# A change to a kernel

A Trainium2 kernel in Tile. Each change is traced through the code before it is run; then its result is given, and at the end why.

## The inputs

From the reference program:

~~~python
D_MODEL = 2048
BATCH = 1
SEQ = 256
DEPTH = 1
N_MIXERS = 3
HEAD_DIM = 64
N_HEADS = D_MODEL // HEAD_DIM
BRANCH = N_HEADS * HEAD_DIM
N_KV_A = N_HEADS // 8
KV_A = N_KV_A * HEAD_DIM
WINDOW = 128
BLOCK = 128
NORM_EPS = 1e-6
NEG = -1e30
A_COLS = BRANCH + 2 * KV_A + BRANCH
B_COLS = 4 * BRANCH
C_COLS = 4 * BRANCH + N_HEADS
CHUNK = 64
Q_BLOCK = 128
EPS = 1e-6
NEG_INF = -1e30
MLA_HEADS = 16
MLA_Q_RANK = 768
MLA_KV_RANK = 512
MLA_NOPE = 128
MLA_ROPE = 64
MLA_V = 128
MLA_QK = MLA_NOPE + MLA_ROPE
ROPE_THETA = 10000.0
DIFF_HEADS = 8
DIFF_HEAD_DIM = 128
DIFF_V = 2 * DIFF_HEAD_DIM
N_BRANCH = 2
MLA_MIX = MLA_HEADS * MLA_V
DIFF_MIX = DIFF_HEADS * DIFF_V
D_FF = -(-8 * D_MODEL // (3 * 256)) * 256
IN_SIZES = (MLA_Q_RANK, MLA_KV_RANK, MLA_ROPE,
            DIFF_HEADS * 2 * DIFF_HEAD_DIM, DIFF_HEADS * 2 * DIFF_HEAD_DIM, DIFF_MIX,
            N_BRANCH * D_MODEL)
D_IN = sum(IN_SIZES)
_drawn_inputs = setup_inputs
def setup_inputs(seed=0):
    out = dict(first_inputs(seed))
    for name, value in second_inputs(seed + 1).items():
        if name != "x":
            out[name + "_2"] = value
    return out
def setup_inputs(seed=0):
    import zlib
    import numpy as np
    out = dict(_drawn_inputs(seed))
    spreads = {}
    factors = {'g_post': 3.282,
     'attn_norm_g_2': 4.602,
     'b_gate_2': 25.136,
     'q_norm_g_2': 8.0,
     'kv_norm_g_2': 8.0,
     'lambda_k2_2': 7.221,
     'diff_norm_g_2': 28.549,
     'ffn_norm_g_2': 5.144,
     'final_norm_g_2': 7.875}
    for name, (base, spread) in spreads.items():
        noise = np.random.default_rng([zlib.crc32(name.encode()), seed]).standard_normal(out[name].shape)
        drawn = base * np.exp(spread * noise) if base else spread * noise
        out[name] = __import__('jax').numpy.asarray(drawn.astype(out[name].dtype))
    for name, factor in factors.items():
        out[name] = (out[name] * factor).astype(out[name].dtype)
    return out
~~~

## The kernel

This version passes the check below. Lines that stand in the diff are not repeated here, as marked.

~~~python
import math
from contextlib import ExitStack
import numpy as np
import concourse.bass as bass
import concourse.tile as tile
from concourse import mybir
from concourse._compat import with_exitstack
F32 = mybir.dt.float32
F32R = mybir.dt.float32r
AF = mybir.ActivationFunctionType
ALU = mybir.AluOpType
P = 128
S = 256
D = 2048
KD = D // P
DFF = 5632
KF = DFF // P
EPS = 1e-6
BIG = 3.0e38
CH = 16
HALF = 8
N_TILES = 5440
N_CHUNK = N_TILES // CH
G_PRE, G_POST, G_ATTN, G_Q, G_KV, G_FFN, B_GATE, G_DIFF, N_COLS = 0, 16, 32, 48, 54, 58, 74, 106, 108
C_ID, C_ROT, C_COS, C_SIN, C_DA, C_DM, C_DD, N_CST = 0, 128, 256, 512, 768, 1152, 1536, 1920
# ... lines 26 to 62 stand in the diff
        self.active = []
        self.count = 0
        self.ticks = 0
        self.every = 8
        self.apart = 2
    def add(self, work):
        self.queue.append(work)
    def tiles(self, n):
        self.count += n
        if self.count >= self.every:
            self.count = 0
            self.tick()
    def tick(self):
        self.ticks += 1
        for u in self.active:
            if self.ticks - u[1] >= self.apart:
                break
        else:
            if not self.queue:
                return
            u = [self.queue.pop(0), 0]
            self.active.append(u)
        u[1] = self.ticks
        if next(u[0], self) is self:
            self.active.remove(u)
    def drain(self):
        while self.queue or self.active:
            self.tick()
@with_exitstack
def block_kernel(ctx, tc, order, w, xt, cols, bc, fg, cst, out):
    nc = tc.nc
    const = ctx.enter_context(tc.tile_pool(name="const", bufs=1))
    up = ctx.enter_context(tc.tile_pool(name="units", bufs=1))
    raw = ctx.enter_context(tc.tile_pool(name="raw", bufs=3))
    split = ctx.enter_context(tc.tile_pool(name="split", bufs=4))
    small = ctx.enter_context(tc.tile_pool(name="small", bufs=1))
    psum = ctx.enter_context(tc.tile_pool(name="psum", bufs=1, space=bass.MemoryType.PSUM))
    W = Weights(tc, w, raw, split)
    between = Interleave()
    def unit(name, dt=F32):
        return up.tile([P, 512], dt, name=name, tag="u", bufs=NU)
    def sm(name, n=4):
# ... lines 105 to 129 stand in the diff
    nc.vector.memset(mhalf, -0.5)
    def gcol(base, i):
        return colt[:, base + i:base + i + 1]
# ... lines 133 to 144 stand in the diff
            self.i = 0
            self.acc = None
        def add(self, src):
            self.i += 1
            self.last = unit("sq")[:, 0:src.shape[-1]]
            nc.scalar.activation(out=self.last, in_=src, func=AF.Square)
            if self.acc is None:
                self.acc = self.last
            elif self.i < self.n:
                tt(self.acc, self.acc, self.last, ALU.add)
        def sums(self):
            ps = bank("t")
            ops = [(tb, p[:, o + tb * P:o + tb * P + P])
                   for p in (self.acc, self.last) for o in range(0, p.shape[-1], S) for tb in range(2)]
            for j, (tb, a) in enumerate(ops):
# ... lines 160 to 182 stand in the diff
        mm(ps[:, 0:S], lo, hl[:, 0:S], False, last)
        between.tiles(1)
    def gemm(name, m, acts):
        ps = bank("g")
        n = len(acts)
        for k in range(n):
            tile3(ps, name, k * P, m * P, acts[k], k == 0, k == n - 1)
        return ps
    def gemm4(name, ms, acts):
        pp = [bank("g"), bank("g"), bank("s"), bank("s")]
        n = len(acts)
        for k in range(n):
# ... lines 195 to 200 stand in the diff
        for j in range(4, n):
            yield j, gemm(name, m0 + j, acts)
    def nat3(o, hl, tb, hi, lo, first, last):
        xh = hl[:, tb * P:tb * P + P]
        xl = hl[:, S + tb * P:S + tb * P + P]
        mm(o, xh, hi, first, False)
        mm(o, xh, lo, False, False)
        mm(o, xl, hi, False, last)
    def gemm_nat(name, col, acts):
        pp = [bank("g") for _ in range(2)]
        n = len(acts)
        for k in range(n):
            hi, lo = W.take(name, k * P, col, 4)
            for tb in range(2):
                nat3(pp[tb], acts[k], tb, hi, lo, k == 0, k == n - 1)
            between.tiles(4)
        return pp
    def total(o, ps):
        nc.scalar.copy(out=o, in_=ps[:, S:])
        tt(o, o, ps[:, 0:S], ALU.add)
    def scaled(o, ps, rb):
        total(o, ps)
        tt(o, o, rb, ALU.mult)
    def scores(parts, ps):
        n = len(parts)
        for j, (q, k) in enumerate(parts):
            mm(ps[:, 0:P], q[:, 0:P], k[:, 0:P], j == 0, False)
        for j, (q, k) in enumerate(parts):
            mm(ps[:, P:384], q[:, P:S], k[:, 0:S], False, j == n - 1)
    def exps(ps, table, scale, negmax, sums, init):
        t = unit("prob")[:, 0:384]
        for qb, (a, b) in enumerate(((0, P), (P, 384))):
            nc.vector.tensor_tensor_reduce(out=t[:, a:b], in0=ps[:, a:b], in1=table[:, a:b], scale=-scale,
                                           scalar=init, op0=ALU.add, op1=ALU.min,
                                           accum_out=negmax[:, qb:qb + 1])
        for qb, (a, b) in enumerate(((0, P), (P, 384))):
# ... lines 237 to 258 stand in the diff
        for j in range(2):
            tile3(ps_k[j], "in_a", k * P, D + j * P, h[k], k == 0, k == KD - 1)
# ... lines 261 to 280 stand in the diff
        negmax, sums, t = sm("negmax"), sm("sums"), sm("tiny")
        p = []
        for e in range(2):
            ps = bank("s")
            rng = slice(64 * e, 64 * e + 64)
            scores([(q[rng], k_a[rng, kt * S:kt * S + S])], ps)
            slope = 2.0 ** (-8.0 * (heads[e] + 1) / 32)
            bias = unit("bias")[:, 0:384]
            nc.scalar.activation(out=bias, in_=tab_a, func=AF.Copy, scale=8.0 * slope)
            p.append(exps(ps, bias, 0.125, negmax[:, 2 * e:2 * e + 2], sums[:, 2 * e:2 * e + 2],
                          negsink[:, heads[e]:heads[e] + 1]))
        for e in range(2):
            nc.vector.tensor_scalar(out=t[:, 2 * e:2 * e + 2], in0=negmax[:, 2 * e:2 * e + 2],
                                    scalar1=sinks[:, heads[e]:heads[e] + 1], scalar2=None, op0=ALU.add)
        nc.scalar.activation(out=t, in_=t, func=AF.Exp)
        rec = sm("rec")
        tt(rec, t, sums, ALU.add)
        nc.vector.reciprocal(out=rec, in_=rec)
        for e in range(2):
            nc.scalar.activation(out=p[e][:, 0:P], in_=p[e][:, 0:P], func=AF.Copy, scale=rec[:, 2 * e:2 * e + 1])
# ... lines 301 to 307 stand in the diff
        for e in range(2):
            mm(ps[64 * e:64 * e + 64, 0:S], vs[2 * e], pts[e][:, 0:S], True, False)
# ... lines 310 to 325 stand in the diff
        nc.vector.scalar_tensor_tensor(out=z, in0=z, scalar=0.5, in1=half(o_a[j // 2], j), op0=ALU.mult, op1=ALU.mult)
        split_scaled(z, None, hl)
        g.append(hl)
    for j in range(16):
        ps = gemm("in_a", 20 + j, h)
        if j % 2 == 0:
            z2, th2 = unit("z"), unit("th")
        z, th = half(z2, j), half(th2, j)
# ... lines 334 to 363 stand in the diff
    rot_m = unit("rot_m")
# ... lines 365 to 392 stand in the diff
        acts = []
        for m, ps in banks:
            t = unit("c")[:, 0:S]
            total(t, ps)
            sq.add(t)
            hl = unit(f"c{gbase}_{m}", F32R)
            split_scaled(t, gcol(gbase, m), hl)
            acts.append(hl)
# ... lines 401 to 406 stand in the diff
        ps = bank("t")
        mm(ps[:, 0:S], rot, a, True, True)
        b = unit("rope_t")[:, 0:S]
# ... lines 410 to 432 stand in the diff
        scores([(qn, kn), (qr[rng], kr[rng])], ps)
        p = exps(ps, tab_m, scale_m, negmax, sums, BIG)
        nc.vector.reciprocal(out=rec[:, 0:2], in_=sums[:, 0:2])
        nc.scalar.activation(out=p[:, 0:P], in_=p[:, 0:P], func=AF.Copy, scale=rec[:, 0:1])
        nc.vector.tensor_scalar(out=p[:, P:384], in0=p[:, P:384], scalar1=rec[:, 1:2], scalar2=None, op0=ALU.mult)
        yield
        pt = transposed(p)
        yield
        ps = bank("t")
        mm(ps[:, 0:S], v[0], pt[:, 0:S], True, False)
# ... lines 443 to 457 stand in the diff
            ps = gemm("uk", 4 * u + i, ckv)
            if i % 2 == 0:
                kn.append(unit("k_n"))
            scaled(half(kn[-1], i), ps, rb_kv)
        pp = gemm_nat("uv", u * 512, ckv)
        v = []
        for tb in range(2):
            t = unit("v_m")
            nc.scalar.activation(out=t, in_=pp[tb], func=AF.Copy, scale=r_kv[:, tb:tb + 1])
# ... lines 467 to 477 stand in the diff
            if i % 2 == 0:
                qn.append(unit("q_n"))
            scaled(half(qn[-1], i), ps, rb_q)
            between.add(attend_m(4 * u + i, half(qn[-1], i), half(qr, i // 2), half(kn[i // 2], i),
                                 [t[:, i * P:i * P + P] for t in v]))
    y_d = [None] * 16
    scale_d = 1.0 / math.sqrt(128.0)
    g_d = const.tile([P, 2], F32, name="g_d")
    nc.vector.tensor_scalar(out=g_d, in0=colt[:, G_DIFF:G_DIFF + 2], scalar1=0.8, scalar2=None, op0=ALU.mult)
    tab_d = unit("tab_d")[:, 0:384]
    nc.scalar.dma_start(out=tab_d, in_=cst[:, C_DD:C_DD + 384])
    def attend_d(head, q, k, v):
        negmax, sums, rec = sm("negmax"), sm("sums"), sm("rec")
        slope = 2.0 ** -(head + 1)
        bias = unit("bias")[:, 0:384]
        nc.scalar.activation(out=bias, in_=tab_d, func=AF.Copy, scale=slope / scale_d)
        p = []
        for m in range(2):
            ps = bank("s")
            scores([(half(q, m), half(k, m))], ps)
            p.append(exps(ps, bias, scale_d, negmax[:, 2 * m:2 * m + 2], sums[:, 2 * m:2 * m + 2], BIG))
        nc.vector.reciprocal(out=rec, in_=sums)
        nc.vector.tensor_scalar(out=rec[:, 2:4], in0=rec[:, 2:4], scalar1=neglam, scalar2=None, op0=ALU.mult)
        for qb, (a, b) in enumerate(((0, P), (P, 384))):
            nc.scalar.activation(out=p[1][:, a:b], in_=p[1][:, a:b], func=AF.Copy, scale=rec[:, 2 + qb:3 + qb])
            nc.vector.scalar_tensor_tensor(out=p[0][:, a:b], in0=p[0][:, a:b], scalar=rec[:, qb:qb + 1],
                                           in1=p[1][:, a:b], op0=ALU.mult, op1=ALU.add)
        yield
        pt = transposed(p[0])
        yield
        ps = bank("t")
        mm(ps[:, 0:S], pt[:, 0:P], v[0], True, False)
        mm(ps[:, S:], pt[:, P:S], v[0], False, False)
        mm(ps[:, S:], pt[:, S:384], v[1], False, True)
        o = unit("o_d")
        ms = sm("ms_d", 2)
        for qb in range(2):
            nc.scalar.activation(out=half(o, qb), in_=half(ps, qb), func=AF.Square, accum_out=ms[:, qb:qb + 1])
        r = rstd(ms, S)
        for qb in range(2):
            nc.vector.tensor_scalar(out=half(o, qb), in0=half(ps, qb), scalar1=r[:, qb:qb + 1], scalar2=None,
                                    op0=ALU.mult)
        yield
        ps = bank("t")
        for dt in range(2):
            for qb in range(2):
                nc.tensor.transpose(out=ps[:, dt * S + qb * P:dt * S + qb * P + P],
                                    in_=o[:, qb * S + dt * P:qb * S + dt * P + P], identity=ident)
        for dt in range(2):
            y_d[2 * head + dt] = unit(f"y_d{2 * head + dt}", F32R)
            split_scaled(half(ps, dt), g_d[:, dt:dt + 1], y_d[2 * head + dt])
    hb = const.tile([P, 32], F32, name="hb")
    nc.vector.tensor_scalar(out=hb, in0=colt[:, B_GATE:B_GATE + 32], scalar1=0.5, scalar2=None, op0=ALU.mult)
    def gate(m, o):
        ps = gemm("gate", m, h)
        scaled(o, ps, rb_2)
        nc.scalar.activation(out=o, in_=o, func=AF.Tanh, scale=0.5, bias=hb[:, m:m + 1])
    mer = []
    for u in range(4):
        qk = []
        for c in (0, 16):
            for i in range(4):
                ps = gemm("dqk", c + 4 * u + i, h)
                if i % 2 == 0:
                    qk.append(unit("qk_d"))
                scaled(half(qk[-1], i), ps, rb_2)
        pp = gemm_nat("dv", u * 512, h)
        v = []
        for tb in range(2):
            t = unit("v_d")
            nc.scalar.activation(out=t, in_=pp[tb], func=AF.Copy, scale=r_2[:, tb:tb + 1])
            v.append(t)
        if u == 0:
            between.drain()
        for i in range(2):
            between.add(attend_d(2 * u + i, qk[i], qk[2 + i], [half(t, i) for t in v]))
        if u == 0:
            for m in range(16):
                if m % 2 == 0:
                    t2, m2 = unit("gate"), unit("m")
                gate(m, half(t2, m))
                ps = gemm("mla", m, y_m)
                t = half(m2, m)
                total(t, ps)
                nc.vector.scalar_tensor_tensor(out=t, in0=half(t2, m), scalar=1.0, in1=t, op0=ALU.add, op1=ALU.mult)
                mer.append(t)
    gates = []
    for m in range(16):
        if m % 2 == 0:
            t2 = unit("gate")
        gate(16 + m, half(t2, m))
        gates.append(half(t2, m))
    between.drain()
    mg = []
    for m in range(16):
        ps = gemm("diff", m, y_d)
        if m % 2 == 0:
            t2 = unit("md")
        t = half(t2, m)
        total(t, ps)
        nc.vector.scalar_tensor_tensor(out=t, in0=gates[m], scalar=1.0, in1=t, op0=ALU.add, op1=ALU.mult)
        tt(t, t, mer[m], ALU.add)
        hl = unit(f"mg{m}", F32R)
        nc.scalar.activation(out=hl[:, 0:S], in_=t, func=AF.Copy, scale=0.5)
        nc.vector.scalar_tensor_tensor(out=hl[:, S:], in0=t, scalar=0.5, in1=hl[:, 0:S].bitcast(F32),
                                       op0=ALU.mult, op1=ALU.subtract)
        mg.append(hl)
    sq = Squares(16)
    x2 = []
    h = []
    for m, ps in blocks("out", 0, 16, mg):
        t = x1[m]
        tt(t, t, ps[:, 0:S], ALU.add)
        tt(t, t, ps[:, S:], ALU.add)
        x2.append(t)
        hl = unit(f"h3_{m}", F32R)
        split_scaled(t, gcol(G_FFN, m), hl)
        h.append(hl)
        sq.add(t)
    rb = unit("rb_3")[:, 0:S]
# ... lines 598 to 604 stand in the diff
                yield
                ps = bank("t")
                for i in range(4):
                    nc.tensor.transpose(out=ps[:, i * P:i * P + P], in_=x2[4 * cb + i][:, tb * P:tb * P + P],
                                        identity=ident)
                t = unit("x2n")
                nc.scalar.copy(out=t, in_=ps)
                x2n.append(t)
    between.every, between.apart = 16, 1
    between.add(after_out())
    act = []
    for m in range(0, KF):
        if m == 0:
            b4 = gemm4("ffn", [0, KF, 1, KF + 1], h)
        t = unit("ffn")
        zg, zu = t[:, 0:S], t[:, S:]
        ps = b4[2 * m] if m < 2 else gemm("ffn", m, h)
        scaled(zg, ps, rb)
        nc.scalar.activation(out=zg, in_=zg, func=AF.Silu)
        ps = b4[2 * m + 1] if m < 2 else gemm("ffn", KF + m, h)
        total(zu, ps)
        tt(zu, zu, zg, ALU.mult)
        hl = unit(f"act{m}", F32R)
        split_scaled(zu, None, hl)
# ... lines 629 to 656 stand in the diff
def _constants():
    c = np.zeros((P, N_CST), np.float32)
    c[:, C_ID:C_ID + P] = np.eye(P)
    for b in (0, 64):
        for i in range(32):
            c[b + 32 + i, C_ROT + b + i] = -1.0
            c[b + i, C_ROT + b + 32 + i] = 1.0
    inv = np.float32(10000.0) ** (-np.arange(0, 64, 2, dtype=np.float32) / np.float32(64))
    ang = (np.arange(S, dtype=np.float32)[:, None] * inv[None, :]).astype(np.float32)
    for b in range(4):
        c[b * 32:b * 32 + 32, C_COS:C_COS + S] = np.cos(ang).T
        c[b * 32:b * 32 + 32, C_SIN:C_SIN + S] = np.sin(ang).T
    q = np.arange(P)[:, None]
    k = np.arange(S)[None, :]
    for q0, o, n in ((0, 0, P), (P, P, S)):
        qq, kk = q + q0, k[:, :n]
        dist = qq - kk
        c[:, C_DA + o:C_DA + o + n] = np.where((dist >= 0) & (dist < 128), -dist, -1e30)
        ok = kk // 64 <= qq // 64
        c[:, C_DM + o:C_DM + o + n] = np.where(ok, 0.0, -1e30)
        c[:, C_DD + o:C_DD + o + n] = np.where(ok, -np.abs(dist), -1e30)
    return c
def _columns(v):
    return np.asarray(v, np.float32).reshape(-1, P).T
def _matrices(i):
    pairs = []
    for j in range(16):
        kt = j // 8
        for hd in (16 * kt + j % 8, 16 * kt + 8 + j % 8):
            pairs.extend(range(hd * 64, hd * 64 + 64))
    pairs = np.array(pairs)
    in_a, in_2 = i["w_in_a"][0], i["w_in_2"][0]
    uq = i["w_uq_2"][0].reshape(768, 16, 192)
    ukv = i["w_ukv_2"][0].reshape(512, 16, 256)
    kpe = in_2[:, 1280:1344]
    ffn = np.concatenate([i["w_ffn_gate_2"][0], i["w_ffn_up_2"][0]], axis=1)
    return {
        "in_a": np.concatenate([in_a[:, :2048][:, pairs], in_a[:, 2048:2560], in_a[:, 2560:][:, pairs]], axis=1),
        "out_a": i["w_out_a"][0][pairs],
        "in_2": in_2[:, :1280],
        "kpe": np.concatenate([kpe, kpe], axis=1),
        "dqk": in_2[:, 1344:5440],
        "dv": in_2[:, 5440:7488],
        "gate": in_2[:, 7488:],
        "uq": np.concatenate([uq[:, :, :128].reshape(768, -1), uq[:, :, 128:].reshape(768, -1)], axis=1),
        "uk": ukv[:, :, :128].reshape(512, -1),
        "uv": ukv[:, :, 128:].reshape(512, -1),
        "mla": i["w_mla_proj_2"][0],
        "diff": i["w_diff_proj_2"][0],
        "out": i["w_out_2"][0],
        "ffn": ffn,
        "down": i["w_ffn_down_2"][0],
    }
def kernel(**inputs):
    import concourse.bacc as _bacc
    from concourse.bass_utils import run_bass_kernel_spmd as _run
    i = {k: np.asarray(v) for k, v in inputs.items() if 0 not in np.asarray(v).shape}
    nc = _bacc.Bacc("TRN2", target_bir_lowering=False, num_devices=1)
    arrays = {
        "xt": np.ascontiguousarray(i["x"][0].T.reshape(KD, P, S).transpose(1, 0, 2)),
        "cols": np.ascontiguousarray(np.concatenate([_columns(i[n]) for n in (
            "g_pre", "g_post", "attn_norm_g_2", "q_norm_g_2", "kv_norm_g_2", "ffn_norm_g_2", "b_gate_2",
            "diff_norm_g_2")], axis=1)),
        "bc": np.tile(np.concatenate([i[n].reshape(-1) for n in (
            "sinks_a", "lambda_q1_2", "lambda_q2_2", "lambda_k1_2", "lambda_k2_2")])[None], (P, 1)),
        "fg": np.tile(i["final_norm_g_2"].reshape(1, D), (P, 1)),
        "cst": _constants(),
    }
    shapes = {"w": (N_CHUNK, P, CH * P), **{n: a.shape for n, a in arrays.items()}}
    ap = {n: nc.dram_tensor(n, s, F32, kind="ExternalInput").ap() for n, s in shapes.items()}
    out = nc.dram_tensor("out", (S, D), F32, kind="ExternalOutput").ap()
    order = []
    with tile.TileContext(nc) as tc:
        block_kernel(tc, order, ap["w"], ap["xt"], ap["cols"], ap["bc"], ap["fg"], ap["cst"], out)
    assert len(order) <= N_CHUNK * CH, len(order)
    mats = _matrices(i)
    w = np.zeros((N_CHUNK, P, CH * P), np.float32)
    for n, (name, r, c) in enumerate(order):
        o = (n % CH) * P
        w[n // CH, :, o:o + P] = mats[name][r:r + P, c:c + P]
    arrays["w"] = w
    res = _run(nc, [arrays], core_ids=[0])
    return res.results[0]["out"].reshape(1, S, D)
~~~

## The check

Each version is built for the chip and then run in the instruction-level simulator with its race detector on. The run must end, and the outputs must be finite and agree with the reference within bounds. A version can fail by a data race, a semaphore race, a deadlock, NaN or inf, wrong values, a read of memory that it has not written, or a refusal by the build. The simulator fills memory that was never written with NaN and refuses most reads of bytes that still belong to an earlier tile. Tile gives a tile its slot at its first write; tiles of one tag take their slots in the order in which the code first writes them, while other ready work may be reordered; a deadlock over slots is found when the kernel is built.

## Change 1, to the kernel above

~~~diff
--- before.py
+++ after.py
@@ -26,37 +26,77 @@
 class Weights:
     def __init__(self, tc, w, raw, split):
         self.nc = tc.nc
+        self.tc = tc
         self.w = w
         self.raw = raw
         self.split = split
         self.order = []
         self.loaded = {}
-        self.step = None
-    def load(self, c, halves=(0, 1)):
+        self.halves = {}
+        self.pinned = ()
+        self.fine = 0
+    def load(self, c, first=0, n=CH):
         if c not in self.loaded:
             self.loaded[c] = self.raw.tile([P, CH * P], F32, name="w_raw", tag="w_raw", bufs=3)
         t = self.loaded[c]
-        a, b = halves[0] * HALF * P, (halves[-1] + 1) * HALF * P
+        a, b = first * P, (first + n) * P
         self.nc.sync.dma_start(out=t[:, a:b], in_=self.w[c][:, a:b])
+    def pin(self, after, until):
+        i = len(self.order)
+        self.pinned = range(i + after, i + until)
+    def cut(self, i, parts=None):
+        if i in self.halves:
+            return
+        nc = self.nc
+        c = i // CH
+        if c not in self.loaded:
+            self.load(c)
+        o = (i % CH) * P
+        src = self.loaded[c][:, o:o + HALF * P]
+        if o:
+            self.loaded.pop(c)
+        if parts is not None:
+            self.halves[i] = parts
+            for j, (hi, lo) in enumerate(parts):
+                q = slice(j * HALF * P // 2, (j + 1) * HALF * P // 2)
+                nc.scalar.copy(out=hi, in_=src[:, q])
+                nc.vector.tensor_tensor(out=lo, in0=src[:, q], in1=hi.bitcast(F32), op=ALU.subtract)
+            return
+        hi = self.split.tile([P, HALF * P], F32R, name="w_hi", tag="w_hi", bufs=4)
+        lo = self.split.tile([P, HALF * P], F32R, name="w_lo", tag="w_lo", bufs=4)
+        n_cut = 2 if i < self.fine else 1
+        for j in range(n_cut):
+            q = slice(j * HALF * P // n_cut, (j + 1) * HALF * P // n_cut)
+            a = nc.scalar.copy(out=hi[:, q], in_=src[:, q])
+            b = nc.vector.tensor_tensor(out=lo[:, q], in0=src[:, q], in1=hi.bitcast(F32)[:, q], op=ALU.subtract)
+            if i in self.pinned:
+                self.tc.keep_in_program_order(a)
+                self.tc.keep_in_program_order(b)
+        self.halves[i] = [(hi, lo)]
     def take(self, name, row, col, n=1):
-        nc = self.nc
         i = len(self.order)
-        if i % CH == 0:
-            if i // CH not in self.loaded:
-                self.load(i // CH)
-            self.cur = self.loaded.pop(i // CH)
         if i % HALF == 0:
-            o = (i % CH) * P
-            src = self.cur[:, o:o + HALF * P]
-            self.hi = self.split.tile([P, HALF * P], F32R, name="w_hi", tag="w_hi", bufs=4)
-            self.lo = self.split.tile([P, HALF * P], F32R, name="w_lo", tag="w_lo", bufs=4)
-            nc.scalar.copy(out=self.hi, in_=src)
-            nc.vector.tensor_tensor(out=self.lo, in0=src, in1=self.hi.bitcast(F32), op=ALU.subtract)
+            self.cut(i)
+            if i + HALF in self.pinned:
+                self.cut(i + HALF)
+            self.cur = self.halves.pop(i)
         assert i % HALF + n <= HALF
         for j in range(n):
             self.order.append((name, row, col + j * P))
-        o = (i % HALF) * P
-        return self.hi[:, o:o + n * P], self.lo[:, o:o + n * P]
+        per = HALF // len(self.cur)
+        o = (i % per) * P
+        return tuple(t[:, o:o + n * P] for t in self.cur[i % HALF // per])
+class Lazy:
+    def __init__(self, n, make):
+        self.n = n
+        self.make = make
+        self.made = []
+    def __len__(self):
+        return self.n
+    def __getitem__(self, k):
+        while len(self.made) < min(k + 2, self.n):
+            self.made.append(self.make(len(self.made)))
+        return self.made[k]
 class Interleave:
     def __init__(self):
         self.queue = []
@@ -105,25 +145,33 @@
         return small.tile([P, n], F32, name=name, tag="sm", bufs=16)
     def bank(tag):
         return psum.tile([P, 512], F32, name=f"ps_{tag}", tag=tag, bufs={"g": 4, "s": 2, "t": 2}[tag])
+    def half(t, i):
+        return t[:, (i % 2) * S:(i % 2) * S + S]
+    def pin(ins):
+        tc.keep_in_program_order(ins)
     def mm(o, a, b, start, stop):
         nc.tensor.matmul(out=o, lhsT=a, rhs=b, start=start, stop=stop, skip_group_check=True)
     def tt(o, a, b, op):
         nc.vector.tensor_tensor(out=o, in0=a, in1=b, op=op)
     colt = const.tile([P, N_COLS], F32, name="colt")
-    nc.scalar.dma_start(out=colt, in_=cols)
-    x_t = []
-    for i in range(8):
-        t = unit(f"x_t{i}")
-        nc.sync.dma_start(out=t.rearrange("p (a b) -> p a b", a=2), in_=xt[:, 2 * i:2 * i + 2, :])
-        x_t.append(t)
-        if i < 6:
-            W.load(i // 2, (i % 2,))
+    x_t = [unit(f"x_t{i}") for i in range(8)]
+    def load_x(k):
+        nc.sync.dma_start(out=half(x_t[k // 2], k), in_=xt[:, k, :])
+    load_x(0)
+    nc.sync.dma_start(out=colt, in_=cols)
+    W.load(0, 0, 4)
+    load_x(1)
+    W.load(0, 4, 4)
+    for k in range(2, 16, 2):
+        nc.sync.dma_start(out=x_t[k // 2].rearrange("p (a b) -> p a b", a=2), in_=xt[:, k:k + 2, :])
+        if k < 12:
+            W.load(k // 4, 8 * (k // 2 % 2), 8)
     ident = const.tile([P, P], F32, name="ident")
-    nc.scalar.dma_start(out=ident, in_=cst[:, C_ID:C_ID + P])
+    nc.gpsimd.dma_start(out=ident, in_=cst[:, C_ID:C_ID + P])
     sinks = const.tile([P, 32], F32, name="sinks")
-    nc.scalar.dma_start(out=sinks, in_=bc[:, 0:32])
+    nc.gpsimd.dma_start(out=sinks, in_=bc[:, 0:32])
     tab_a = unit("tab_a")[:, 0:384]
-    nc.scalar.dma_start(out=tab_a, in_=cst[:, C_DA:C_DA + 384])
+    nc.gpsimd.dma_start(out=tab_a, in_=cst[:, C_DA:C_DA + 384])
     ones = const.tile([P, P], F32, name="ones")
     nc.vector.memset(ones, 1.0)
     mhalf = const.tile([P, 2], F32, name="mhalf")
@@ -133,12 +181,13 @@
     def split_scaled(src, g, hl):
         hi = hl[:, 0:S]
         if g is None:
-            nc.scalar.copy(out=hi, in_=src)
-            tt(hl[:, S:], src, hi.bitcast(F32), ALU.subtract)
+            a = nc.scalar.copy(out=hi, in_=src)
+            b = nc.vector.tensor_tensor(out=hl[:, S:], in0=src, in1=hi.bitcast(F32), op=ALU.subtract)
         else:
-            nc.scalar.activation(out=hi, in_=src, func=AF.Copy, scale=g)
-            nc.vector.scalar_tensor_tensor(out=hl[:, S:], in0=src, scalar=g, in1=hi.bitcast(F32),
-                                           op0=ALU.mult, op1=ALU.subtract)
+            a = nc.scalar.activation(out=hi, in_=src, func=AF.Copy, scale=g)
+            b = nc.vector.scalar_tensor_tensor(out=hl[:, S:], in0=src, scalar=g, in1=hi.bitcast(F32),
+                                               op0=ALU.mult, op1=ALU.subtract)
+        return a, b
     class Squares:
         def __init__(self, n):
             self.n = n
@@ -160,23 +209,26 @@
                 mm(ps[:, tb:tb + 1], a, ones[:, 0:1], j == 0, j == len(ops) - 1)
             return ps[:, 0:2]
     def rstd(src, dim, scale=None):
-        t = sm("ms", 2)
+        n = src.shape[-1]
+        t = sm("ms", n)
         if scale is None:
             nc.vector.tensor_scalar(out=t, in0=src, scalar1=1.0 / dim, scalar2=EPS, op0=ALU.mult, op1=ALU.add)
         else:
             nc.vector.scalar_tensor_tensor(out=t, in0=src, scalar=1.0 / dim, in1=scale, op0=ALU.mult, op1=ALU.mult)
             nc.vector.tensor_scalar(out=t, in0=t, scalar1=EPS, scalar2=None, op0=ALU.add)
-        r = sm("rstd", 2)
-        nc.gpsimd.tensor_tensor(out=r, in0=t, in1=mhalf, op=ALU.pow)
+        r = sm("rstd", n)
+        nc.gpsimd.tensor_tensor(out=r, in0=t, in1=mhalf[:, 0:n], op=ALU.pow)
         return r
-    def rows(r, rb):
+    def rows(r, rb=None):
         dg = unit("diag")[:, 0:S]
         for tb in range(2):
             nc.vector.tensor_scalar(out=dg[:, tb * P:tb * P + P], in0=ident, scalar1=r[:, tb:tb + 1], scalar2=None,
                                     op0=ALU.mult)
         ps = bank("t")
         mm(ps[:, 0:S], ones, dg, True, True)
-        nc.vector.tensor_copy(out=rb, in_=ps[:, 0:S])
+        if rb is not None:
+            nc.vector.tensor_copy(out=rb, in_=ps[:, 0:S])
+        return ps[:, 0:S]
     def tile3(ps, name, row, col, hl, first, last):
         hi, lo = W.take(name, row, col)
         mm(ps, hi, hl, first, False)
@@ -195,6 +247,16 @@
             for j, m in enumerate(ms):
                 tile3(pp[j], name, k * P, m * P, acts[k], k == 0, k == n - 1)
         return pp
+    def gemm_sum(name, m, acts):
+        ps = bank("g")
+        n = len(acts)
+        for k in range(n):
+            hi, lo = W.take(name, k * P, m * P)
+            mm(ps[:, 0:S], hi, acts[k][:, 0:S], k == 0, False)
+            mm(ps[:, 0:S], hi, acts[k][:, S:], False, False)
+            mm(ps[:, 0:S], lo, acts[k][:, 0:S], False, k == n - 1)
+            between.tiles(1)
+        return ps
     def blocks(name, m0, n, acts):
         for j, ps in enumerate(gemm4(name, range(m0, m0 + 4), acts)):
             yield j, ps
@@ -237,22 +299,25 @@
             nc.scalar.activation(out=t[:, a:b], in_=t[:, a:b], func=AF.Exp, scale=-1.0, bias=negmax[:, qb:qb + 1],
                                  accum_out=sums[:, qb:qb + 1])
         return t
-    def transposed(p):
+    def transposed(p, on_act=False):
         ps = bank("t")
         for j in range(3):
             nc.tensor.transpose(out=ps[:, j * P:j * P + P], in_=p[:, j * P:j * P + P], identity=ident)
         pt = unit("prob_t")[:, 0:384]
-        nc.vector.tensor_copy(out=pt, in_=ps[:, 0:384])
+        if on_act:
+            nc.scalar.copy(out=pt, in_=ps[:, 0:384])
+        else:
+            nc.vector.tensor_copy(out=pt, in_=ps[:, 0:384])
         return pt
-    def half(t, i):
-        return t[:, (i % 2) * S:(i % 2) * S + S]
     sq = Squares(8)
-    h = []
-    for i in range(8):
-        for j in range(2):
-            hl = unit(f"h{2 * i + j}", F32R)
-            split_scaled(half(x_t[i], j), gcol(G_PRE, 2 * i + j), hl)
-            h.append(hl)
+    def first_h(k):
+        hl = unit(f"h{k}", F32R)
+        for ins in split_scaled(half(x_t[k // 2], k), gcol(G_PRE, k), hl):
+            pin(ins)
+        return hl
+    h = Lazy(KD, first_h)
+    W.pin(0, 64)
+    W.fine = 16
     ps_k = [bank("g"), bank("g")]
     ps_v = bank("s")
     for k in range(KD):
@@ -261,20 +326,25 @@
         hi, lo = W.take("in_a", k * P, D + 256, 2)
         for tb in range(2):
             nat3(half(ps_v, tb), h[k], tb, hi, lo, k == 0 and tb == 0, k == KD - 1 and tb == 1)
-    for i in range(8):
-        sq.add(x_t[i])
-    r_a = rstd(sq.sums(), D)
-    rbs = unit("rb_a")
-    rb = rbs[:, 0:S]
-    rows(r_a, rb)
+    r_a = const.tile([P, 2], F32, name="r_a")
+    rb = unit("rb_a")[:, 0:S]
     negsink = const.tile([P, 32], F32, name="negsink")
-    nc.vector.tensor_scalar(out=negsink, in0=sinks, scalar1=-1.0, scalar2=None, op0=ALU.mult)
     k_a = unit("k_a")
-    for j in range(2):
-        scaled(half(k_a, j), ps_k[j], rb)
     v_a = unit("v_a")
-    for tb in range(2):
-        nc.scalar.activation(out=half(v_a, tb), in_=half(ps_v, tb), func=AF.Copy, scale=r_a[:, tb:tb + 1])
+    def first_norm():
+        for i in range(8):
+            sq.add(x_t[i])
+            if i % 2:
+                yield
+        nc.vector.tensor_copy(out=r_a, in_=rstd(sq.sums(), D))
+        yield
+        rows(r_a, rb)
+        yield
+        for j in range(2):
+            scaled(half(k_a, j), ps_k[j], rb)
+        for tb in range(2):
+            nc.scalar.activation(out=half(v_a, tb), in_=half(ps_v, tb), func=AF.Copy, scale=r_a[:, tb:tb + 1])
+        nc.vector.tensor_scalar(out=negsink, in0=sinks, scalar1=-1.0, scalar2=None, op0=ALU.mult)
     def attend_a(j, q, o):
         kt = j // 8
         heads = (16 * kt + j % 8, 16 * kt + 8 + j % 8)
@@ -301,7 +371,7 @@
             nc.vector.tensor_scalar(out=p[e][:, P:384], in0=p[e][:, P:384], scalar1=rec[:, 2 * e + 1:2 * e + 2],
                                     scalar2=None, op0=ALU.mult)
         yield
-        pts = [transposed(p[e]) for e in range(2)]
+        pts = [transposed(p[e], e == 1) for e in range(2)]
         yield
         ps = bank("t")
         vs = [v_a[:, tb * S + (2 * kt + e) * 64:tb * S + (2 * kt + e) * 64 + 64] for e in range(2) for tb in range(2)]
@@ -310,16 +380,31 @@
         for e in range(2):
             mm(ps[64 * e:64 * e + 64, P:S], vs[2 * e + 1], pts[e][:, S:384], False, True)
         nc.scalar.copy(out=o, in_=ps[:, 0:S])
-    between.every, between.apart = 8, 2
+        done.add(j)
+    done = set()
+    between.every, between.apart = 2, 1
+    between.add(first_norm())
     o_a = []
     for j in range(16):
         ps = gemm("in_a", j, h)
+        if j == 0:
+            between.drain()
+            between.every, between.apart = 9, 2
         if j % 2 == 0:
             q, o = unit("q_a"), unit("o_a")
             o_a.append(o)
         scaled(half(q, j), ps, rb)
         between.add(attend_a(j, half(q, j), half(o, j)))
-    z_a = []
+    lam = unit("lam")
+    nc.gpsimd.dma_start(out=lam, in_=bc[:, 32:544])
+    tt(lam[:, 0:S], lam[:, 0:S], lam[:, S:], ALU.mult)
+    dots = sm("dots", 2)
+    nc.vector.tensor_reduce(out=dots, in_=lam[:, 0:S].rearrange("p (a b) -> p a b", a=2), op=ALU.add,
+                            axis=mybir.AxisListType.X)
+    nc.scalar.activation(out=dots, in_=dots, func=AF.Exp)
+    neglam = const.tile([P, 1], F32, name="neglam")
+    tt(neglam, dots[:, 1:2], dots[:, 0:1], ALU.subtract)
+    nc.vector.tensor_scalar(out=neglam, in0=neglam, scalar1=0.2, scalar2=None, op0=ALU.subtract)
     g = []
     def gate_a(j, z):
         hl = unit(f"g{j}", F32R)
@@ -334,30 +419,48 @@
         scaled(z, ps, rb)
         nc.scalar.activation(out=th, in_=z, func=AF.Tanh, scale=0.5)
         nc.vector.scalar_tensor_tensor(out=z, in0=th, scalar=1.0, in1=z, op0=ALU.add, op1=ALU.mult)
+        while j not in done:
+            between.tick()
         gate_a(j, z)
     between.drain()
     y = []
     sq = Squares(16)
-    for m, ps in blocks("out_a", 0, 16, g):
-        if m % 2 == 0:
-            y2 = unit("y")
-        t = half(y2, m)
+    y2 = [unit("y") for _ in range(8)]
+    n_next = len(W.order) + KD * KD
+    for m, ps in blocks("out_a", 0, 15, g):
+        t = half(y2[m // 2], m)
         total(t, ps)
         sq.add(t)
         nc.scalar.activation(out=t, in_=t, func=AF.Copy, scale=gcol(G_POST, m))
         y.append(t)
-    rb = unit("rb_y")[:, 0:S]
-    rows(rstd(sq.sums(), D), rb)
-    h = []
+        if m in (5, 8, 11):
+            W.cut(len(W.order))
+            W.cut(len(W.order) + HALF)
+            for i in range(2):
+                W.cut(n_next + (m - 5) // 3 * CH + i * HALF,
+                      [(unit("w_hi_u", F32R), unit("w_lo_u", F32R)) for _ in range(2)])
+    ps = gemm_sum("out_a", 15, g)
+    sq.add(ps[:, 0:S])
+    rb = rows(rstd(sq.sums(), D))
+    t = half(y2[7], 1)
+    nc.scalar.activation(out=t, in_=ps[:, 0:S], func=AF.Copy, scale=gcol(G_POST, 15))
+    y.append(t)
     x1 = []
-    for k in range(KD):
-        t = y[k]
-        tt(t, t, rb, ALU.mult)
-        tt(t, t, half(x_t[k // 2], k), ALU.add)
-        x1.append(t)
+    def residual_1(k):
+        if k == len(x1) and k < KD:
+            t = y[k]
+            pin(nc.vector.tensor_tensor(out=t, in0=t, in1=rb, op=ALU.mult))
+            pin(nc.vector.tensor_tensor(out=t, in0=t, in1=half(x_t[k // 2], k), op=ALU.add))
+            x1.append(t)
+    def second_h(k):
+        residual_1(k)
+        residual_1(k + 1)
         hl = unit(f"h2_{k}", F32R)
-        split_scaled(t, gcol(G_ATTN, k), hl)
-        h.append(hl)
+        for ins in split_scaled(x1[k], gcol(G_ATTN, k), hl):
+            pin(ins)
+        return hl
+    h = Lazy(KD, second_h)
+    W.pin(48, 64)
     rope = unit("rope")
     nc.scalar.dma_start(out=rope, in_=cst[:, C_COS:C_COS + 512])
     cos, sin = rope[:, 0:S], rope[:, S:]
@@ -365,28 +468,18 @@
     rot, tab_m = rot_m[:, 384:512], rot_m[:, 0:384]
     nc.scalar.dma_start(out=rot, in_=cst[:, C_ROT:C_ROT + P])
     nc.scalar.dma_start(out=tab_m, in_=cst[:, C_DM:C_DM + 384])
-    lam = unit("lam")
-    nc.scalar.dma_start(out=lam, in_=bc[:, 32:544])
-    tt(lam[:, 0:S], lam[:, 0:S], lam[:, S:], ALU.mult)
-    dots = sm("dots", 2)
-    nc.vector.tensor_reduce(out=dots, in_=lam[:, 0:S].rearrange("p (a b) -> p a b", a=2), op=ALU.add,
-                            axis=mybir.AxisListType.X)
-    nc.scalar.activation(out=dots, in_=dots, func=AF.Exp)
-    neglam = const.tile([P, 1], F32, name="neglam")
-    tt(neglam, dots[:, 1:2], dots[:, 0:1], ALU.subtract)
-    nc.vector.tensor_scalar(out=neglam, in0=neglam, scalar1=0.2, scalar2=None, op0=ALU.subtract)
     r_2 = const.tile([P, 2], F32, name="r_2")
     r2sq = const.tile([P, 2], F32, name="r2sq")
     rb2_kr = unit("rb2_kr")
     rb_2, kr = rb2_kr[:, 0:S], rb2_kr[:, S:]
     rb_lat = unit("rb_lat")
     rb_kv, rb_q = rb_lat[:, 0:S], rb_lat[:, S:]
+    sq_2 = Squares(16)
     def norm_2():
-        sq = Squares(16)
-        for t in x1:
-            sq.add(t)
+        sq = sq_2
         nc.vector.tensor_copy(out=r_2, in_=rstd(sq.sums(), D))
         tt(r2sq, r_2, r_2, ALU.mult)
+        yield
         rows(r_2, rb_2)
     def latent(banks, n, gbase, rb):
         sq = Squares(n)
@@ -401,6 +494,7 @@
         r = const.tile([P, 2], F32, name=f"lat_r{gbase}")
         def finish():
             tt(r, rstd(sq.sums(), n * P, r2sq), r_2, ALU.mult)
+            yield
             rows(r, rb)
         return acts, r, finish
     def rotate(a):
@@ -410,23 +504,37 @@
         tt(b, ps[:, 0:S], sin, ALU.mult)
         tt(a, a, cos, ALU.mult)
         tt(a, a, b, ALU.add)
+    def fin(f):
+        yield
+        yield
+        yield from f()
     between.every, between.apart = 5, 3
     ckv, r_kv, fin_kv = latent(blocks("in_2", 6, 4, h), 4, G_KV, rb_kv)
-    def norms():
-        norm_2()
-        yield
-        fin_kv()
-    between.add(norms())
     ps = gemm("kpe", 0, h)
-    def k_rope(ps):
+    def norms(ps):
+        for i, t in enumerate(x1):
+            sq_2.add(t)
+            if i % 4 == 3:
+                yield
+        for _ in range(5):
+            yield
+        yield from norm_2()
+        yield
         scaled(kr, ps, rb_2)
+        yield from fin_kv()
+        yield
         yield
         rotate(kr)
-    between.add(k_rope(ps))
+    between.add(norms(ps))
+    between.apart = 1
     cq, r_q, fin_q = latent(((m, gemm("in_2", m, h)) for m in range(6)), 6, G_Q, rb_q)
+    between.drain()
+    between.add(fin(fin_q))
     y_m = [None] * 16
     scale_m = 1.0 / math.sqrt(192.0)
     def attend_m(head, qn, qr, kn, v):
+        while head // 4 not in roped:
+            yield
         negmax, sums, rec = sm("negmax"), sm("sums"), sm("rec")
         ps = bank("s")
         rng = slice(64 * (head % 2), 64 * (head % 2) + 64)
@@ -443,15 +551,12 @@
         mm(ps[:, P:S], v[1], pt[:, S:384], False, True)
         y_m[head] = unit(f"y_m{head}", F32R)
         split_scaled(ps[:, 0:S], None, y_m[head])
-    def fin(f):
-        f()
-        return
-        yield
-    def rope_q(qr):
+    def rope_q(u, qr):
+        yield
         for i in range(2):
             rotate(half(qr, i))
-        return
-        yield
+        roped.add(u)
+    roped = set()
     for u in range(4):
         kn = []
         for i in range(4):
@@ -467,11 +572,11 @@
             v.append(t)
         if u == 0:
             between.drain()
-            fin_q()
+            between.apart = 3
         qr = unit("q_r")
         for i in range(2):
             scaled(half(qr, i), gemm("uq", 16 + 2 * u + i, cq), rb_q)
-        between.add(rope_q(qr))
+        between.add(rope_q(u, qr))
         qn = []
         for i in range(4):
             ps = gemm("uq", 4 * u + i, cq)
@@ -598,7 +703,9 @@
     r_3 = const.tile([P, 2], F32, name="r_3")
     x2n = []
     def after_out():
+        yield
         nc.vector.tensor_copy(out=r_3, in_=rstd(sq.sums(), D))
+        yield
         rows(r_3, rb)
         for cb in range(4):
             for tb in range(2):
@@ -629,28 +736,45 @@
         act.append(hl)
     between.drain()
     tot = sm("tot", 8)
-    xo = []
+    fgt = []
     for cb in range(4):
-        pp = gemm_nat("down", cb * 512, act)
-        fgt = unit("fgt")
-        nc.scalar.dma_start(out=fgt, in_=fg[:, cb * 512:cb * 512 + 512])
-        for tb in range(2):
+        t = unit("fgt")
+        nc.gpsimd.dma_start(out=t, in_=fg[:, cb * 512:cb * 512 + 512])
+        fgt.append(t)
+    def residual(cb, tb, ps):
+        t = x2n[2 * cb + tb]
+        nc.vector.scalar_tensor_tensor(out=t, in0=ps, scalar=r_3[:, tb:tb + 1], in1=t, op0=ALU.mult, op1=ALU.add)
+        nc.scalar.activation(out=unit("sqn"), in_=t, func=AF.Square, accum_out=tot[:, 4 * tb + cb:4 * tb + cb + 1])
+    for cb in range(3):
+        for tb, ps in enumerate(gemm_nat("down", cb * 512, act)):
+            residual(cb, tb, ps)
             t = x2n[2 * cb + tb]
-            nc.vector.scalar_tensor_tensor(out=t, in0=pp[tb], scalar=r_3[:, tb:tb + 1], in1=t, op0=ALU.mult,
-                                           op1=ALU.add)
-            s = unit("sqn")
-            nc.scalar.activation(out=s, in_=t, func=AF.Square, accum_out=tot[:, 4 * tb + cb:4 * tb + cb + 1])
-            tt(t, t, fgt, ALU.mult)
-    ms = sm("ms_f", 2)
-    nc.vector.tensor_reduce(out=ms, in_=tot.rearrange("p (a b) -> p a b", a=2), op=ALU.add, axis=mybir.AxisListType.X)
-    r = rstd(ms, D)
-    for cb in range(4):
-        for tb in range(2):
+            tt(t, t, fgt[cb], ALU.mult)
+    pp = [bank("g") for _ in range(2)]
+    n_held = 4 * HALF // 4
+    held = []
+    for k in range(KF):
+        hi, lo = W.take("down", k * P, 3 * 512, 4)
+        if k < KF - n_held:
+            for tb in range(2):
+                nat3(pp[tb], act[k], tb, hi, lo, k == 0, False)
+        else:
+            held.append((k, hi, lo))
+    for tb in range(2):
+        for k, hi, lo in held:
+            nat3(pp[tb], act[k], tb, hi, lo, False, k == KF - 1)
+        residual(3, tb, pp[tb])
+        ms = sm("ms_f", 1)
+        nc.vector.tensor_reduce(out=ms, in_=tot[:, 4 * tb:4 * tb + 4], op=ALU.add, axis=mybir.AxisListType.X)
+        r = rstd(ms, D)
+        for cb in range(4):
             t = x2n[2 * cb + tb]
-            if tb:
-                nc.vector.tensor_scalar(out=t, in0=t, scalar1=r[:, tb:tb + 1], scalar2=None, op0=ALU.mult)
+            if cb == 3:
+                nc.vector.scalar_tensor_tensor(out=t, in0=t, scalar=r, in1=fgt[cb], op0=ALU.mult, op1=ALU.mult)
+            elif cb == 1:
+                nc.vector.tensor_scalar(out=t, in0=t, scalar1=r, scalar2=None, op0=ALU.mult)
             else:
-                nc.scalar.activation(out=t, in_=t, func=AF.Copy, scale=r[:, tb:tb + 1])
+                nc.scalar.activation(out=t, in_=t, func=AF.Copy, scale=r)
             nc.sync.dma_start(out=out[tb * P:tb * P + P, cb * 512:cb * 512 + 512], in_=t)
     order.extend(W.order)
 NU = 71
~~~

### Trace

1. The diff, hunk by hunk.
 - Weights: `load` takes tile ranges. `cut` splits one 8-tile half into `w_hi`/`w_lo` (4 slots each) or into `u` tiles given as `parts`. `pin` and `Lazy` are new.
 - Start: x, `colt` and chunks 0-2 on `nc.sync`; constants on `nc.gpsimd`.
 - `rstd` takes a width of 1 or 2, `rows` returns its PSUM, and `gemm_sum` is new.
 - First norm becomes an interleaved generator; `h` becomes lazy; `done` gates `gate_a`; the lambda code moves up.
 - out_a: 15 blocks plus `gemm_sum`, 24 `u` tiles for weights cut early, and `rb` left in PSUM tag `t`.
 - Second norm, kv and q norms, and rope are respread; `roped` gates `attend_m`.
 - Tail: four `fgt` tiles, eight held weight steps, and per-`tb` final norms.

2. Initial loads. `W.load(0, 0, 4)`, `W.load(0, 4, 4)` and k=2 (`8 * (2 // 2 % 2)` = 8) fill tiles 0-15 of chunk 0. k=4 and 6 fill chunk 1; k=8 and 10 fill chunk 2; k=12 and 14 load none. x blocks 0 and 1 go singly to the halves of `x_t[0]`, and pairs 2-15 to `x_t[1..7]`. All bytes are covered.

3. `take` and `cut` in the K/V loop. At i=0, `cut(0)` and `cut(8)` run; at i=8 the first call returns early and `cut(16)` runs; at i=56, 64 is outside the pinned range. At most two halves are live against four slots. The first half of a chunk leaves `loaded[c]` in place and the second pops it. `cut(48)` loads chunk 3 into the raw slot that chunk 0 left. With `n_cut` 2, the slices of 512 columns match the first two loads. `h[0]` builds two entries and each later `h[k]` at most one more, all from earlier writes. The pinned instructions depend only on instructions earlier in the code, so holding them in code order adds no backward edge. `keep_in_program_order` itself is not printed.

4. First norm. Does anything read `rb`, `k_a` or `v_a` before they are written? `first_norm` yields 4+1+1 times, so it takes seven steps. With `every` 2, the 16 tiles of j=0 give eight ticks, and `between.drain()` precedes `scaled(half(q, j), ps, rb)` in any case. Banks: `ps_k` holds two `g` and j=0 takes a third; `ps_v` holds one `s`; sums and rows use `t`. `rb` and `sq` are closed over, but neither is rebound before the drain. `negsink` is written there too, before any `attend_a`.

5. `while j not in done: between.tick()`. Each tick ages the active units or pops the queue, and `attend_a(j)` was queued earlier, so the loop ends. `done` is bound before the first tick that can run `attend_a`. The write of `o` then comes before `gate_a` in code. Live `u` tiles here: x 8, h 16, four fixed, o 8, q about 5, work tiles about 10, with each new g offset by q and o freed; below 71.

6. Early cuts. The order length before out_a is 64+256+256 = 576, so `n_next` = 832, chunk 52. At m=5 the length is 576+64+32 = 672, a chunk edge. Cuts 672 and 680 take two `w_hi` slots beside the two in use: four of four, no block. The in_2 keys are 832, 840, then 848, 856, then 864, 872. On `take`, `per` is 4 and `self.cur[i % HALF // per]` picks the right 512 columns. `W.pin(48, 64)` covers 880 to 895; `take` at 872 cuts 880 itself. Live `u`: x 8, g 16, y 8, weights 24, squares 2 = 58. The h2 tiles follow once g is released. No slot cycle.

7. `gemm_sum`. It adds hi·act_hi, hi·act_lo and lo·act_hi into one 256-column region, which equals `total` on the older two-region form. Start is only on k=0 of the first matmul and stop on the last. The PSUM page of the Trainium skill says the first matmul of a group clears the bits of its whole bank; nothing else uses that bank. `sq.add` is the sixteenth, so it stays as `last`, as `sums` expects. `y2[7]` half 1 gets the scaled copy from PSUM.

8. `rb = rows(...)` in PSUM. `residual_1` reads one PSUM and one SBUF input on VectorE, within the PSUM page's limit of one PSUM tensor input. One `t` bank stays held until residual 15; the in_2 gemm4 ticks find an empty queue, so nothing needs two others. Is `rb` rebound before the lazy reads? The next rebinding is `rb_3`, after all 16 entries are made. `residual_1(k + 1)` appends in order and stops at 16, so `norms` sees a full `x1`.

9. norms and q. `norms` writes `r2sq`, then `rb_2`, then `kr`, then `rb_kv`, then rotates; `between.drain()` comes before u=0 reads `rb_kv` or `r_kv`. The kpe bank holds one `g` of four. `fin(fin_q)` is drained before `scaled(half(qr, i), ...)`. `attend_m` spins on `roped`, but `rope_q` is queued ahead and stands earlier in `active`, so it takes its second step.

10. Does the slower rope overfill `u`? Per u there are 68 tiles, about 12 ticks, against 14 steps plus about two idle ones. At the end of u=3 some 10 heads are done: fixed 38 (h2 16, x1 8, ckv 4, cq 6, rope and rows 4), y_m 10, the newest set 7, the older about 5, work tiles about 4: 64 of 71. It fits, and ckv and cq release next.

11. `after_out`. Its two new yields delay `rows(r_3, rb)` to the third tick. The m=0 `gemm4` has 64 tiles; `every` 16 gives at least four ticks, and `apart` 1 lets each step. So `rb` is written in code before `scaled(zg, ps, rb)`. This is the narrowest order; it holds by one tick.

12. Tail. All tiles total 5440; the last column block starts at 5264, and k=36 at 5408, a half edge. Eight held steps of four tiles are four halves: all four slots, each freed by an earlier matmul. Live `u`: act 44, x2n 8, fgt 4, sqn about 1. `pp[0]` and `pp[1]` are separate banks, with start at k=0 and stop at k=43. Blocks 0-2 multiply by `fgt` after the square; block 3 does it in the final stt. `ms` is [P,1], and `mhalf[:, 0:n]` matches.

13. Operands and space. GpSimd handles only SBUF here. `scale=r` passes a whole [P,1] tile, as `neglam` already goes to `scalar1`. New constant storage is `r_a`, 8 bytes of data per partition, padded to 32.

14. No fault was met. The riskiest new access is the read of `rb` at ffn m=0, closed by the third tick of `gemm4`; next is the four-slot hold, closed by alignment at 5408. What remains open is the unprinted pinning call. The forecast is a pass.

Verdict before the run: it passes the check (chance of passing: 83 in 100).

### Result

The version passed the check.

## Why change 1 passed

A near version deadlocked:

~~~text
DeadlockException: Deadlock detected!
Tile w_hi_3643 (needed by I-3645, InstTensorCopy from kernel.py::70) is waiting for a slot of tag 'w_hi' (without tag= or offset=, a tile's tag is its name) of pool 'split' (bufs=4); all of that tag's slots are held by w_hi_3586, w_hi_3590, w_hi_3596, w_hi_3600.
Tile w_raw_4113 (needed by I-4114, InstDMACopy from kernel.py::43) is waiting for a slot of tag 'w_raw' (without tag= or offset=, a tile's tag is its name) of pool 'raw' (bufs=3); all of that tag's slots are held by w_raw_3641, w_raw_3973, w_raw_4016.
If the tiles on a line above must be live at the same time, raise bufs= for their tag or give some of them another tag.
[cut]
~~~

From that version to this one (the hunks that bear on the fault; 9 others are left out):

~~~diff
--- before.py
+++ after.py
@@ -427,4 +427,5 @@
     sq = Squares(16)
     y2 = [unit("y") for _ in range(8)]
+    n_next = len(W.order) + KD * KD
     for m, ps in blocks("out_a", 0, 15, g):
         t = half(y2[m // 2], m)
@@ -433,7 +434,10 @@
         nc.scalar.activation(out=t, in_=t, func=AF.Copy, scale=gcol(G_POST, m))
         y.append(t)
-    n_next = len(W.order) + KD
-    for i in range(0, 64, HALF):
-        W.cut(n_next + i, None if i < 32 else [(unit("w_hi_u", F32R), unit("w_lo_u", F32R)) for _ in range(2)])
+        if m in (5, 8, 11):
+            W.cut(len(W.order))
+            W.cut(len(W.order) + HALF)
+            for i in range(2):
+                W.cut(n_next + (m - 5) // 3 * CH + i * HALF,
+                      [(unit("w_hi_u", F32R), unit("w_lo_u", F32R)) for _ in range(2)])
     ps = gemm_sum("out_a", 15, g)
     sq.add(ps[:, 0:S])
~~~

The place that could most easily break is the four-slot `w_hi` tag around out_a's last column. After the 15 blocks the order length is 576 + 240 = 816, so `gemm_sum` needs halves 816 and 824.

The near version first cut 832, 840, 848 and 856 into `w_hi` (`None if i < 32`). Those four slots free only after in_2 matmuls. These need the entries of `h`, which need `rb`, whose sums need the output of `gemm_sum`, which needs a `w_hi` for 816. The message fits: `w_hi_3643` waits while four earlier `w_hi` tiles hold the tag. It is half 816, with `w_raw_3641` its chunk: counted from `w_hi_3600` with one number for each tile and each instruction, the remaining cuts end at 3639, the bank of `gemm_sum` is 3640, the chunk 3641 and the half's `w_hi` 3643. The `w_raw` line is then a consequence.

The passing version calls `W.cut(len(W.order))` and the next half first, at lengths 672, 720 and 768. It puts the six early halves 832 to 872 into `u` tiles through `parts`, so no in_2 half holds `w_hi` before out_a ends.

The deciding rule is the stated one: a slot is given at first write, in code order within a tag. The message shows it. Near and passing builds differ in other lines too, and no run isolates this one.

On a chip. No chip run of this version is shown, and a pass in the simulator leaves that open.

The trace in hindsight. Step 6 decided it: 672 is a chunk edge, two own halves join two in use, and the early halves sit in 24 `u` tiles; 58 recounts. It did not count `w_raw` slots. 

Step 14 ranks the `rb` read first, though the neighbouring failure lay in step 6's cuts. Step 10's tick and live-tile counts are estimates; its 68 tiles and 14 steps recount. Step 3 rests on the unprinted `keep_in_program_order`. The pass settles, for this build, the doubts about pinning, `u` space and the `rb` order.

To carry over. When weights are cut ahead of their use, count the slots of the tag in code order and check that the early tiles do not hold all of them until work that still needs a slot of that same tag.
